# A change to a kernel

A Trainium2 kernel in Tile. Each change is traced through the code before it is run; then its result is given, and at the end why.

## The inputs

From the reference program:

~~~python
D_MODEL = 1024
BATCH = 1
SEQ = 1024
DEPTH = 1
GRID_W = 64
EPS = 1e-6
ATTN_HEADS = 8
ATTN_KV_HEADS = 2
ATTN_HEAD_DIM = 64
ATTN_WIDTH = ATTN_HEADS * ATTN_HEAD_DIM
KV_WIDTH = ATTN_KV_HEADS * ATTN_HEAD_DIM
Q_BLOCK = 128
ROPE_THETA = 10000.0
MLSTM_HEADS = 4
MLSTM_HEAD_DIM = 128
MLSTM_WIDTH = MLSTM_HEADS * MLSTM_HEAD_DIM
MLSTM_CHUNK = 64
CONV_WIDTH = 5
N_GATES = 4 * MLSTM_HEADS
FORGET_BIAS_LO = 3.0
FORGET_BIAS_HI = 6.0
MIX_WIDTH = ATTN_WIDTH + MLSTM_WIDTH
IN_PROJ_WIDTH = ATTN_WIDTH + 2 * KV_WIDTH + 4 * MLSTM_WIDTH + N_GATES
FFN_HIDDEN = 256 * ((8 * D_MODEL + 3 * 256 - 1) // (3 * 256))
HEAD_DIM = 64
MIX_WIDTH_2 = D_MODEL
FOX_HEADS = (MIX_WIDTH_2 // 2) // HEAD_DIM
SWA_Q_HEADS = (MIX_WIDTH_2 // 2) // HEAD_DIM
SWA_KV_HEADS = 2
SWA_GROUP = SWA_Q_HEADS // SWA_KV_HEADS
WINDOW = 128
RMS_EPS = 1e-6
FOX_W = FOX_HEADS * HEAD_DIM
SWA_W = SWA_Q_HEADS * HEAD_DIM
SWA_KV_W = SWA_KV_HEADS * HEAD_DIM
_drawn_inputs = setup_inputs
def setup_inputs(seed=0):
    out = dict(first_inputs(seed))
    for name, value in second_inputs(seed + 1).items():
        if name != "x":
            out[name + "_2"] = value
    return out
def setup_inputs(seed=0):
    import zlib
    import numpy as np
    out = dict(_drawn_inputs(seed))
    spreads = {}
    factors = {'norm_mix_g': 8.0,
     'q_norm_g': 8.0,
     'k_norm_g': 8.0,
     'conv_b': 200.0,
     'mlstm_norm_g': 33.208,
     'norm_ffn_g': 3.961,
     'final_norm_g': 8.108,
     'sinks_2': 64.0,
     'b_ada_2': 5.733,
     'g_pre_2': 3.399,
     'g_post_2': 13.622}
    for name, (base, spread) in spreads.items():
        noise = np.random.default_rng([zlib.crc32(name.encode()), seed]).standard_normal(out[name].shape)
        drawn = base * np.exp(spread * noise) if base else spread * noise
        out[name] = jnp.asarray(drawn.astype(out[name].dtype))
    for name, factor in factors.items():
        out[name] = (out[name] * factor).astype(out[name].dtype)
    return out
~~~

## The kernel

This version passes the check below. Parts that the changes do not touch are left out, as marked.

~~~python
import math
from contextlib import ExitStack
import numpy as np
import concourse.bass as bass
import concourse.tile as tile
from concourse import mybir
F32 = mybir.dt.float32
F32R = mybir.dt.float32r
BF16 = mybir.dt.bfloat16
I32 = mybir.dt.int32
AF = mybir.ActivationFunctionType
ALU = mybir.AluOpType
# ... lines 13 to 15 left out
P = 128
D = 1024
S = 1024
NT = S // P
NK = D // P
# ... lines 21 to 29 left out
SX = 'B'
NPT = 6
FOXBANKS = dict(A=2, B=2, C=1, O=1)
FOXBANKS2 = dict(A=2, B=3, O=1)
PROGRAM = ("z4 z5 q0 z0 L0 S00 S01 S02 S03 S04 S05 S06 S07 F00 F01 F02 F03 z6 z7 q1 z1 L1 S10 S11 S12 S13 S14 S15 S16 S17 "
           "F10 F11 F12 F13 q2 z2 L2 q3 z3 B F20 F21 F22 F23 L3 F30 F31 F32 F33")
YORDER = (4, 5, 0, 1, 6, 7, 2, 3)
class Kernel:
    def __init__(self, tc, ins, out):
        self.tc, self.nc, self.i, self.out = tc, tc.nc, ins, out
    def dbg(self, name, ap):
        if name in DIAG:
            self.nc.sync.dma_start(DIAG[name], ap)
    def pool(self, name, bufs=1, space=None, side=None):
        kw = {"name": name, "bufs": bufs}
        if space is not None:
            kw["space"] = space
        else:
            kw["side"] = side or "right"
            kw["reuse_waits"] = "tile"
        return self.tc.tile_pool(**kw)
    def store(self, dst, src):
        getattr(self.nc, STQ).dma_start(dst, src)
    def raw(self):
        return self.wp.tile([P, 1056], F32, name="wr", tag="wr", bufs=2)
# ... lines 55 to 63 left out
            hi, lo = (self.w2.tile([P, 1056], F32R, name=x, tag=x, bufs=4) for x in ("vh", "vl"))
# ... lines 65 to 76 left out
    def mm3(self, ps, l, r, first, last):
        mm = self.nc.tensor.matmul
        mm(ps, l[0], r[0], start=first, stop=False)
        mm(ps, l[0], r[1], start=False, stop=False)
        mm(ps, l[1], r[0], start=False, stop=last)
    def banks(self, **n):
        self.pst.close()
        self.pn = n
        self.pp = self.pst.enter_context(self.tc.tile_pool(name="ps_" + "".join(n), bufs=1, space=PSUM, reuse_waits="tile"))
    def ps(self, tag):
        return self.pp.tile([P, 1024 if tag == "A" else 512], F32, name="ps" + tag, tag=tag, bufs=self.pn[tag])
    def psA(self):
        return self.ps("A")
    def psB(self):
        return self.ps("B")
    def psC(self):
        return self.ps("C")
    def rstd(self, pool, ss, n, scale, tag):
        nc = self.nc
        t = pool.tile([P, n], F32, name=f"rs_{tag}", tag=f"rs_{tag}", bufs=2)
        nc.gpsimd.tensor_scalar(t, ss, scale, EPS, op0=ALU.mult, op1=ALU.add)
        nc.gpsimd.tensor_tensor(t, t, self.mhalf[:, 0:1].to_broadcast([P, n]), op=ALU.pow)
        return t
    def run(self):
        nc, tc = self.nc, self.tc
        with ExitStack() as st:
            e = st.enter_context
            self.cp = e(self.pool("const", side="left"))
            self.wp = e(self.pool("w", side="left"))
            self.left = e(ExitStack())
            self.right = e(ExitStack())
# ... lines 108 to 114 stand in the diff
            self.block2()
    def constants(self):
        nc, cp = self.nc, self.cp
        c = lambda n, name, dt=F32: cp.tile([P, n], dt, name=name)
        self.ident = c(P, "ident")
        nc.gpsimd.memset(self.ident, 0.0)
        nc.gpsimd.affine_select(out=self.ident, in_=self.ident, pattern=[[-1, P]], compare_op=ALU.not_equal,
                                fill=1.0, base=0, channel_multiplier=1)
        self.identr = c(P, "identr", F32R)
# ... lines 124 to 144 left out
    def cond(self, name):
        nc = self.nc
        t = self.cp.tile([P, NK], F32, name="cond_" + name)
# ... lines 148 to 150 left out
    def mod_sum(self, pool, cond, src, c0, n, tags, acc_tag):
        nc = self.nc
        acc = pool.tile([P, n], F32, name="acc", tag=acc_tag[0], bufs=acc_tag[1])
        for k in range(NK):
            tag, bufs = tags[k % len(tags)]
            w = pool.tile([P, n], F32, name="wa", tag=tag, bufs=bufs)
            nc.sync.dma_start(w, src[k * P:(k + 1) * P, c0:c0 + n])
            if k == 0:
                nc.vector.tensor_scalar(acc, w, cond[:, 0:1], None, op0=ALU.mult)
            else:
                nc.vector.scalar_tensor_tensor(acc, w, cond[:, k:k + 1], acc, op0=ALU.mult, op1=ALU.add)
        return acc
    def mod_col(self, pool, cond, src, j, bias, n=512, tags=(("wa", 4),), acc_tag=("acc", 2)):
        nc = self.nc
        col = self.cp.tile([P, NK], F32, name=f"mod{j}_{src.tensor.name}")
        m = n // P
        for h in range(D // n):
            acc = self.mod_sum(pool, cond, src, j * D + h * n, n, tags, acc_tag)
            ps = self.ps(self.mt)
            for k in range(m):
                nc.tensor.matmul(ps[:, k:k + 1], acc[:, k * P:(k + 1) * P], self.ones[:, 0:1], start=True, stop=True)
            nc.vector.tensor_add(col[:, m * h:m * h + m], ps[:, :m], bias[:, j * NK + m * h:j * NK + m * h + m])
        return col
    def mod_row(self, pool, cond, src, j, bias_src, n=512, tags=(("wa", 4),), acc_tag=("acc", 2), row_pool=None, row_tag="mb"):
        nc = self.nc
        d = self.dp.tile([1, D], F32, name=f"drow{j}_{src.tensor.name}")
        for h in range(D // n):
            acc = self.mod_sum(pool, cond, src, j * D + h * n, n, tags, acc_tag)
            for q in range(0, n, 512):
                c = slice(h * n + q, h * n + q + 512)
                ps = self.ps(self.mt)
                nc.tensor.matmul(ps[0:1, :], self.ones[:, 0:1], acc[:, q:q + 512], start=True, stop=True)
                b = (row_pool or pool).tile([1, D], F32, name="mb", tag=row_tag, bufs=1)[:, :512]
                nc.sync.dma_start(b, bias_src[0:1, j * D + c.start:j * D + c.stop])
                nc.vector.tensor_add(b, ps[0:1, :], b)
                self.store(d[:, c], b)
        return d
    def gcol(self, name, sc):
        nc = self.nc
        t = self.cp.tile([P, NK], F32, name="G_" + name)
        nc.sync.dma_start(t, self.i[name])
        nc.vector.scalar_tensor_tensor(t, sc, 1.0, t, op0=ALU.add, op1=ALU.mult)
        return t
    def h_tiles(self, ks=range(NK), halves=range(2)):
        mk = lambda n: self.hp.tile([P, 512], F32R, name=n, tag="h", bufs=self.hbufs)
        return {(x, k): (mk(f"hh{x}{k}"), mk(f"hl{x}{k}")) for x in halves for k in ks}
    def sumsq(self, pool, x, scale=1.0):
        nc = self.nc
        junk = pool.tile([P, D], F32, name="junk", tag="junk", bufs=1)
        ss = pool.tile([P, 1], F32, name="ss", tag="ss", bufs=2)
        nc.scalar.activation(junk, x, AF.Square, accum_out=ss)
        return ss
# ... lines 203 to 209 stand in the diff
            nc.scalar.activation(f, ps, AF.Identity, scale=G[:, k:k + 1], bias=sh[:, k:k + 1])
            hi, lo = hT[t4, k]
            nc.vector.tensor_copy(hi, f)
            nc.vector.tensor_sub(lo, f, hi.bitcast(F32))
    def proj_tok(self, hT, groups, t):
        c = slice(t % 4 * P, (t % 4 + 1) * P)
        for k in range(NK):
            l = [x[:, c] for x in hT[t // 4, k]]
            mm = self.nc.tensor.matmul
# ... lines 219 to 221 left out
            for ps, r in groups:
                mm(ps, l[1], r[k][0], start=False, stop=(k == NK - 1))
    def proj_T(self, hT, page, half, ps, width=P):
        for k in range(NK):
            s = slice(k * width, (k + 1) * width)
            self.mm3(ps, (page[0][:, s], page[1][:, s]), hT[half, k], k == 0, k == NK - 1)
    def pages_tok(self, src, per, width, wide=True):
        r = []
        for p in range(src.shape[0]):
            hi, lo = self.page(src[p], per * width, wide=wide if wide is not None else p >= 2)
            for q in range(per):
                s = slice(q * width, (q + 1) * width)
                r.append((hi[:, s], lo[:, s]))
        return r
    def block1(self):
# ... lines 237 to 241 left out
        hT = self.h_tiles()
        with self.pool("p0") as p0:
            xs = [p0.tile([P, D], F32, name="x0", tag="x0", bufs=4) for t in range(NT)]
            def norm(t):
                x = xs[t]
                nc.sync.dma_start(x, i["x"][t * P:(t + 1) * P, :])
                ss = self.sumsq(p0, x)
                r = self.rstd(p0, ss, 1, 1.0 / D, "n")
                nc.vector.tensor_scalar(x, x, r[:, 0:1], None, op0=ALU.mult)
            sc1 = self.mod_col(p0, cond, i["w_ada"], 1, bada, tags=(("wa", 12),))
            for t in range(4):
                norm(t)
            sh1 = self.mod_col(p0, cond, i["w_ada"], 0, bada, tags=(("wa", 12),))
            G1 = self.gcol("norm_mix_g", sc1)
            self.to_hT(p0, xs[:4], 0, G1, sh1, hT)
            for t in range(4, 8):
                norm(t)
            self.to_hT(p0, xs[4:], 1, G1, sh1, hT)
        self.dbg("hT0", hT[0, 0][0].bitcast(F32))
        self.banks(X=2, B=2, C=2, F=2)
        for n in "XXBBCCFF":
            self.ps(n)
        self.mt = self.st = "F"
        with self.pool("mem") as self.pe, self.pool("mem2") as p:
            for n, b in (("W", 3), ("st", 1), ("yq1", 1), ("yk1", 1), ("yq0", 1), ("yk0", 1)):
                self.pe.tile([P, D], F32, name=n, tag=n, bufs=b)
# ... lines 268 to 275 left out
            kw = {"n": D, "tags": (("Mb", 3), ("hsum", 2)), "acc_tag": ("og", 3)}
            g1_d = self.mod_row(p, cond, i["w_ada"], 2, i["b_ada"], row_pool=self.pe, row_tag="st", **kw)
            sc2 = self.mod_col(p, cond, i["w_ada"], 4, bada, **kw)
            sh2 = self.mod_col(p, cond, i["w_ada"], 3, bada, **kw)
            g2_d = self.mod_row(p, cond, i["w_ada"], 5, i["b_ada"], row_pool=self.pe, row_tag="st", **kw)
# ... lines 281 to 283 left out
            for h in range(5):
# ... lines 285 to 294 left out
                if h in (2, 3):
                    for n in "qk":
                        self.pe.tile([P, D], F32, name="done", tag=f"y{n}{h % 2}", bufs=1)
                if prev:
                    ym_d.append(self.mem_end(p, prev, og[h - 1]))
                prev = cur
        with self.pool("a1p") as p:
            for n, w in (("stk", 1024), ("xn8", 512), ("yr8", 512), ("yr28", 512), ("sq8", 512)):
                p.tile([P, w], F32, name=n, tag=n, bufs=1 if n == "sq8" else 2)
            q_d, k_d, v1_d = self.qkv1(p, hT)
        self.left.close()
        self.hp, self.hbufs = self.left.enter_context(self.pool("h2", side="left")), 32
        self.banks(A=2, B=3, O=1)
# ... lines 308 to 317 stand in the diff
        v_d = self.dp.tile([4, P, NT, P], F32, name="v_d")
        gb = p.tile([P, NT, 16], F32, name="gb")
        gbias = p.tile([P, 16], F32, name="gbias")
        nc.sync.dma_start(gbias, i["gate_b"].to_broadcast([P, 16]))
        w = self.pages_tok(i["w_vg"], 2, 528)
        for t in range(NT):
            for half in range(2):
                ps = self.psC()
                c = slice(half * 264, (half + 1) * 264)
# ... lines 327 to 331 left out
                self.store(v_d[2 * half:2 * half + 2, :, t, :].rearrange("h p d -> p h d"), v)
        return v_d, gb
    def proj_ogate(self, p, hT, ng, h):
        nc = self.nc
        page = self.page(self.i["w_o"][h], 1024)
        og = p.tile([P, S], F32, name="og", tag="og", bufs=3)
        for half in range(2):
# ... lines 339 to 343 left out
    def conv_pair(self, p, hT, cw, h):
        nc = self.nc
        r = []
        for n in (2 * h, 2 * h + 1):
            page = self.page(self.i["w_qk"][n], 1024)
            xp = self.pe.tile([P, S + 64], F32, name="xp", tag="xp", bufs=1)[:, :S + 4]
            nc.vector.memset(xp[:, 0:2], 0.0)
            nc.vector.memset(xp[:, S + 2:], 0.0)
# ... lines 352 to 355 left out
            y = self.pe.tile([P, S], F32, name="y", tag="y" + "qk"[n % 2] + str(h % 2), bufs=1)
            nc.scalar.activation(y, xp[:, 0:S], AF.Identity, scale=cw[:, n, 0:1], bias=cw[:, n, 5:6])
            for j in range(1, 5):
                nc.vector.scalar_tensor_tensor(y, xp[:, j:j + S], cw[:, n, j:j + 1], y, op0=ALU.mult, op1=ALU.add)
            t = xp[:, 0:S]
            nc.scalar.activation(t, y, AF.Tanh)
            nc.vector.scalar_tensor_tensor(y, t, 1.0, y, op0=ALU.add, op1=ALU.mult)
            self.dbg(f"conv{n}", y[:, :512])
            r.append(y)
# ... lines 365 to 384 left out
    def mem_gates(self, p, gb):
# ... lines 386 to 393 left out
        ps = self.psB()
# ... lines 395 to 401 left out
        for d in range(2):
# ... lines 403 to 406 left out
            step = self.w2.tile([4, 1056], F32, name="step", tag="vh", bufs=4)[:, :S]
            nc.gpsimd.memset(step, 0.0)
            sv = step.rearrange("p (c t) -> p c t", t=P)
            X = self.w2.tile([4, 1056], F32, name="X", tag="vl", bufs=4)
            M = X[:, 0:S]
            Mv = M.rearrange("p (c t) -> p c t", t=P)
            mc, mL = X[:, S:S + 8], X[:, S + 8:S + 16]
            src, dst = (slice(0, NT - 1), slice(1, NT)) if d == 0 else (slice(1, NT), slice(0, NT - 1))
            nc.vector.tensor_copy(sv[:, dst, 0 if d == 0 else P - 1], gp[0:4, src])
            for half in range(2):
                ps = self.psB()
# ... lines 418 to 421 left out
            r, q = (M, step) if d == 0 else (M[:, ::-1], step[:, ::-1])
# ... lines 423 to 426 left out
            self.store(md[d], X[:, :1040])
            Xs.append(M)
        Mcol = self.psB()
# ... lines 430 to 436 left out
        for d in range(2):
            for h in range(4):
                nc.sync.dma_start(mm[:, d, h, :], md[d][h:h + 1, S:S + 16].to_broadcast([P, 16]))
# ... lines 440 to 447 left out
        for n, v in (("b", b), ("acol", a), ("fl", fl), ("ws", ws)):
            self.dbg("g_" + n, v)
        return {"a": a, "fl": fl, "ws": ws, "mm": mm, "dec": dec, "md": md}
    def mem_start(self, p, h, qk, v_d, g):
# ... lines 452 to 458 left out
        for half in range(2):
            ps = self.psB()
# ... lines 461 to 464 left out
        kw = [self.w2.tile([P, 1056], F32, name="kw", tag="vh", bufs=4)[:, :S].rearrange("p (c t) -> p c t", t=P) for d in range(2)]
        for half in range(2):
            ps = self.psB()
            for c in range(4):
                nc.tensor.transpose(ps[:, c * P:(c + 1) * P], k3[:, half * 4 + c, :], self.ident)
            for d in range(2):
                for c in range(4):
                    cc = half * 4 + c
                    nc.scalar.activation(kw[d][:, cc, :], ps[:, c * P:(c + 1) * P], AF.Copy, scale=col[d]("ws")[:, cc:cc + 1])
        return {"h": h, "q3": q3, "v1": v1, "col": col, "st": st, "kw": kw, "W": {}, "qw": {}, "C": {}}
    def mem_prep(self, p, m, d, g):
        nc = self.nc
        h, v1, col, kw = m["h"], m["v1"], m["col"], m["kw"]
        Mb = p.tile([P, NT, P], F32, name="Mb", tag="Mb", bufs=3)
        getattr(nc, MBQ).dma_start(Mb, g["md"][d][h:h + 1, 0:S].rearrange("o (c t) -> o c t", t=P).to_broadcast([P, NT, P]))
# ... lines 480 to 490 left out
        for n in range(0, NT - 1, 3):
            ps = self.ps(SX)
            cs = order[n:min(n + 3, NT - 1)]
            for x, c in enumerate(cs):
                nc.tensor.matmul(ps[:, x * 129:(x + 1) * 129], kw[d][:, c, :], v1[:, c, :], start=True, stop=True)
# ... lines 496 to 535 left out
    def mem_end(self, p, m, og):
        nc = self.nc
        h, hsum = m["h"], m["hsum"]
        self.dbg(f"hsum{h}", hsum)
# ... lines 540 to 543 left out
        r = self.rstd(p, ss, NT, 1.0 / P, "m")
        nc.vector.tensor_tensor(hsum, hsum, r.unsqueeze(2).to_broadcast([P, NT, P]), op=ALU.mult)
        ym = self.dp.tile([2, P, S], F32, name=f"ym_d{h}")
        hi = hsum.rearrange("p c t -> p (c t)")
        for half in range(2):
# ... lines 549 to 554 left out
        self.store(ym[0], hi)
        self.store(ym[1], og)
        self.dbg(f"ymem{h}", hi)
        return ym
    def rope_tile(self, p, ps, n, tab, r, half):
# ... lines 560 to 569 left out
        nc.vector.tensor_tensor(v3(y), v3(xn), tab[:, 0:1, :].to_broadcast([P, n, 64]), op=ALU.mult)
        y2 = p.tile([P, w], F32, name=f"yr2{n}", bufs=2 if n == 8 else 1)
        na = 32 // half
        for a in range(na):
            sw = lambda ap: ap[:, :w].rearrange("p (h a b c) -> p h a b c", a=na, b=2, c=half)[:, :, a]
            tb = tab[:, 1:2, a * 2 * half:(a + 1) * 2 * half].rearrange("p o (b c) -> p o b c", c=half)
# ... lines 576 to 578 left out
    def q_stack(self, p, y, q_d, t, scale=1.0):
# ... lines 580 to 583 left out
        for half in range(2):
# ... lines 585 to 590 left out
            self.store(q_d[half * 4:half * 4 + 4, :, t * P:(t + 1) * P].rearrange("h p t -> p h t"), o)
    def k_stack(self, p, y, k_d, t):
# ... lines 593 to 602 left out
        self.store(k_d[:, :, t * P:(t + 1) * P].rearrange("h p t -> p h t"), o)
    def qkv1(self, p, hT):
        nc, i, dp = self.nc, self.i, self.dp
        q_d = dp.tile([8, P, S], F32, name="q_d")
        k_d = dp.tile([4, P, S], F32, name="k_d")
        v_d = dp.tile([P, NT, 256], F32, name="v1_d")
        if True:
# ... lines 610 to 616 left out
            for which in (1, 0):
                w = self.pages_tok(i["w_q"], 2, 512, None) if which == 0 else self.pages_tok(i["w_kv"], 4, 256, False)
                nh = 8 if which == 0 else 2
                n = nh * 64
                for t in range(NT):
                    ps = self.psC()
                    self.proj_tok(hT, [(ps if which == 0 else ps[:, :256], w)], t)
# ... lines 624 to 627 left out
                    r = self.rstd(p, ss[:, :nh], nh, 1.0 / 64, f"a{which}")
                    tab = p.tile([P, 2, 64], F32, name="tab", bufs=2)
                    nc.sync.dma_start(tab, i["rope1"][t])
                    nc.gpsimd.tensor_tensor(tab, tab, gk if which else gq, op=ALU.mult)
                    y = self.rope_tile(p, ps, nh, tab, r, 16)
                    if which == 0:
                        self.q_stack(p, y, q_d, t)
                    else:
# ... lines 636 to 638 left out
                        self.store(v_d[:, t, :], v.rearrange("p j d -> p (j d)").bitcast(F32))
        return q_d, k_d, v_d
    def attn1(self, p, q_d, k_d, v_d, ym_d):
        nc = self.nc
        V = p.tile([P, NT, 2, P], F32R, name="V1")
        nc.gpsimd.dma_start(V.rearrange("p t j d -> p t (j d)"), v_d.bitcast(F32R))
        yT = {}
        for hp in range(4):
# ... lines 647 to 653 left out
            yT.update(y)
            for qp in range(4):
                O = []
                for x in range(2):
# ... lines 658 to 668 left out
                    O.append(self.pv(pt, NT, NT, lambda kt: V[:, kt, j, :]))
# ... lines 670 to 673 left out
            self.dbg(f"yT{hp}", y[0, hp][0][:, :256].bitcast(F32))
        for h in range(4):
            y = self.h_tiles(ks=[4 + h])
            yT.update(y)
            for half in range(2):
                for x in range(2):
                    nc.gpsimd.dma_start(y[half, 4 + h][x], ym_d[h][x][:, half * 512:(half + 1) * 512].bitcast(F32R))
        return yT
    def rope2_tables(self, p):
        nc, i = self.nc, self.i
        pi_ = p.tile([P, NT], I32, name="pos_i")
        nc.sync.dma_start(pi_, i["positions_2"])
        pos = p.tile([P, NT], F32, name="pos")
# ... lines 687 to 696 stand in the diff
            u = 2.0 ** (math.floor(math.log2(rest)) - 6)
            parts.append(math.floor(rest / u) * u)
            rest -= parts[-1]
        parts.append(rest)
        big = 12582912.0
        for w in range(2):
            nc.vector.tensor_scalar(kk, ang, 1 / two_pi, 0.0 if w == 0 else 0.25, op0=ALU.mult, op1=ALU.add)
            nc.vector.tensor_scalar(kk, kk, big, big, op0=ALU.add, op1=ALU.subtract)
            for n, c in enumerate(parts):
                nc.vector.scalar_tensor_tensor(r, kk, -c, ang if n == 0 else r, op0=ALU.mult, op1=ALU.add)
            if w == 1:
                nc.vector.tensor_scalar(r, r, math.pi / 2, None, op0=ALU.add)
            nc.vector.tensor_scalar(r, r, 3.1415925, -3.1415925, op0=ALU.min, op1=ALU.max)
            if w == 0:
                nc.scalar.activation(tab[:, :, 1, 32:], r, AF.Sin)
                nc.vector.tensor_scalar(tab[:, :, 1, 0:32], tab[:, :, 1, 32:], -1.0, None, op0=ALU.mult)
            else:
                nc.scalar.activation(tab[:, :, 0, 0:32], r, AF.Sin)
                nc.vector.tensor_copy(tab[:, :, 0, 32:], tab[:, :, 0, 0:32])
        self.rope2_d = self.dp.tile([NT, P, P], F32, name="rope2_d")
        self.store(self.rope2_d.rearrange("t p n -> p t n"), tab.rearrange("p t x d -> p t (x d)"))
        self.dbg("rope2", tab)
    def load_r(self, p, ds, tag, bufs=2):
        r = []
        for x, d in enumerate(ds):
            t = p.tile([P, S], F32R, name=f"{tag}{x}", tag=tag, bufs=bufs)
            self.nc.gpsimd.dma_start(t, d.bitcast(F32R))
            r.append(t)
# ... lines 725 to 727 left out
    def soft(self, p, s, nm, n, u, pt, scale=1.0):
        nc = self.nc
        w = n * P
        pr = s if scale < 0 else p.tile([P, S], F32, name="pr", tag="pr", bufs=3)
# ... lines 732 to 735 left out
        for k0 in range(0, n, 4):
            m = min(4, n - k0)
            ps = self.psB()
# ... lines 739 to 742 left out
    def pv(self, pt, n0, n1, V):
        nc = self.nc
        o = self.ps("O")
        for kt in range(n1):
            c = slice(0 if kt < n0 else P, 256)
            for x in range(2):
                nc.tensor.matmul(o[:, c], V(kt), pt[x][kt // 4][:, kt % 4, c], start=(kt == 0 and x == 0), stop=(kt == n1 - 1 and x == 1))
# ... lines 750 to 752 left out
        f = p.tile([P, 256], F32, name="of", tag="of", bufs=2)
# ... lines 754 to 758 left out
    def row(self, p, src, name):
        t = p.tile([P, D], F32, name=name)
        self.nc.sync.dma_start(t, src.to_broadcast([P, D]))
        return t
    def out_groups(self, p, yT, src, post, korder=range(NK)):
        mm = self.nc.tensor.matmul
        w = []
        for ch in range(2):
            for q in range(4):
                hi, lo = self.page(src[ch][q], 1024, wide=2 <= ch * 4 + q < 6, own=p if ch * 4 + q >= 6 else None)
# ... lines 769 to 793 stand in the diff
        xp = self.xst.enter_context(self.pool("x2"))
        self.x2 = [xp.tile([P, D], F32, name=f"x2_{t}") for t in range(NT)]
        hT = {}
        with self.pool("o1") as p:
            g1 = self.row(p, g1_d, "g1")
            for t in range(NT):
                nc.sync.dma_start(self.x2[t], i["x"][t * P:(t + 1) * P, :])
            xh = []
            G2 = self.gcol("norm_ffn_g", sc2)
            def post(t, c, ps):
                m = p.tile([P, 512], F32, name="mix", bufs=2)
                nc.vector.tensor_mul(m, ps, g1[:, c])
                x = self.x2[t]
                nc.vector.tensor_add(x[:, c], x[:, c], m)
                if c.stop == D:
                    self.dbg(f"x2_{t}", x)
                    ss = self.sumsq(p, x)
                    r = self.rstd(p, ss, 1, 1.0 / D, "n")
                    n = p.tile([P, D], F32, name="xh", bufs=4)
                    nc.vector.tensor_scalar(n, x, r[:, 0:1], None, op0=ALU.mult)
                    xh.append(n)
                    if t % 4 == 3:
                        hT.update(self.h_tiles(halves=[t // 4]))
                        self.to_hT(p, xh[-4:], t // 4, G2, sh2, hT)
            self.out_groups(p, yT, i["w_out"], post)
        return hT
# ... lines 820 to 831 stand in the diff
            def load(f):
                return self.page(i["w_gate"][f], 1024, wide=True), self.page(i["w_up"][f], 1024)
            def group(g):
                fs = (2 * g, 2 * g + 1)
                out = [[p.tile([P, S], F32R, name=f"f{x}", tag="f", bufs=8) for x in "hl"] for f in fs]
                if g == 0:
                    w = [load(f) for f in fs]
                    for half in range(2):
                        for x in range(2):
# ... lines 841 to 847 left out
            def down(g, fo):
                n = len(fo)
                w = [self.page(i["w_down"][2 * g + x], 1024, g2, wide=True) for x in range(n)]
                for t in range(NT):
# ... lines 852 to 857 left out
                                s = slice(half * 512, (half + 1) * 512)
                                nc.tensor.matmul(ps[:, s], l[a], w[x][b][:, s], start=first, stop=last)
                    nc.vector.tensor_add(self.x2[t], self.x2[t], ps)
            prev = None
            for g in range(NF // 2):
                fo = group(g)
                if g == NF // 2 - 1:
                    down(g - 1, prev + fo)
                elif prev is not None:
# ... lines 867 to 879 stand in the diff
        nc, i, dp = self.nc, self.i, self.dp
        x_d = dp.tile([NT, P, D], F32, name="x_d")
        self.left.close()
        V = self.left.enter_context(self.pool("v2", side="left")).tile([P, NT, 2, P], F32R, name="V2")
        hst = ExitStack()
# ... lines 885 to 912 stand in the diff
        self.y_d = [dp.tile([P, 2, S], F32, name=f"y_d{c}") for c in range(8)]
        self.z_d = [dp.tile([P, S], F32, name=f"z_d{c}") for c in range(8)]
        self.npt = NPT
        self.banks(**FOXBANKS)
        with ExitStack() as st:
            e = st.enter_context
            bg = e(self.pool("bg2"))
            with self.pool("fox") as p:
                nb = p.tile([P, P], BF16, name="nband")
                nc.vector.tensor_scalar(nb, self.band[:, P:], -1.0, None, op0=ALU.mult)
                sinks = self.swa_sinks(p)
                for w in PROGRAM.split():
# ... lines 925 to 929 left out
                    elif w == "B":
                        self.banks(**FOXBANKS2)
                    elif w[0] == "L":
                        self.fox_load(p, n[0], qf_d, kf_d, vf_d, c_d)
                    elif w[0] == "F":
                        self.fox_step(p, n[0], n[1], nb)
                    else:
                        self.swa_block(p, n[1], n[0], qs_d, ks_d, V, sinks)
        hst.close()
        self.hp = self.left.enter_context(self.pool("h4", side="left"))
        yT = {}
        for n in YORDER:
            y = self.hp.tile([P, 2, S], F32R, name=f"y{n}")
            nc.gpsimd.dma_start(y, self.y_d[n].bitcast(F32R))
            for half in range(2):
                yT[half, n] = [y[:, a, half * 512:(half + 1) * 512] for a in range(2)]
            self.dbg(f"fox{n}", y[:, 0, :512].bitcast(F32))
        self.banks(A=2, B=4)
        self.w2 = self.right.enter_context(self.pool("w2b"))
        self.out2(yT, x_d)
    def proj_vf(self, p, hT):
        nc, i = self.nc, self.i
        vf_d = self.dp.tile([8, P, NT, P], F32, name="vf_d")
        c_d = self.dp.tile([8, S], F32, name="c_d")
        w = self.pages_tok(i["w_vf"], 2, 520)
        fl = p.tile([P, NT, 8], F32, name="fl2")
        fb = p.tile([P, 8], F32, name="fb2")
        nc.sync.dma_start(fb, i["b_fgate_2"].to_broadcast([P, 8]))
        for t in range(NT):
            ab = self.psA()
            a, b = ab[:, :512], ab[:, 512:]
            self.proj_tok(hT, [(a[:, :256], [(x[:, :256], y[:, :256]) for x, y in w]),
                               (b[:, :264], [(x[:, 256:], y[:, 256:]) for x, y in w])], t)
            vs = p.tile([P, 8, P], F32R, name="vs", bufs=2)
            for x, ps in enumerate((a, b)):
                self.split(vs[:, 4 * x:4 * x + 4, 0:64], vs[:, 4 * x:4 * x + 4, 64:],
                           ps[:, :256].rearrange("p (h d) -> p h d", d=64), 0.5)
            self.store(vf_d[:, :, t, :].rearrange("h p d -> p h d"), vs.bitcast(F32))
            nc.vector.tensor_add(fl[:, t, :], b[:, 256:264], fb)
        lf = p.tile([P, 64], F32, name="lf2")
        self.log_sigmoid(p, lf, fl.rearrange("p t h -> p (t h)"), 64, "f")
        rows = p.tile([8, S], F32, name="frow")
        for half in range(2):
            ps = self.ps(self.mt)
            for c in range(4):
                t = half * 4 + c
                nc.tensor.transpose(ps[0:8, c * P:(c + 1) * P], lf[:, t * 8:(t + 1) * 8], self.ident)
            nc.scalar.activation(rows[:, half * 512:(half + 1) * 512], ps[0:8, :], AF.Copy)
        nc.vector.tensor_tensor_scan(rows, self.ones[0:8, 0:1].to_broadcast([8, S]), rows, 0.0, op0=ALU.mult, op1=ALU.add)
        self.store(c_d, rows)
        self.dbg("cum", rows)
        return vf_d, c_d
    def qkv2(self, p, hT, V):
# ... lines 983 to 989 stand in the diff
            for t in range(NT):
                ps = self.psC()
                self.proj_tok(hT, [(ps if which == 0 else ps[:, :256], w)], t)
                tab = p.tile([P, 2, 64], F32, name="tab", bufs=2)
                nc.sync.dma_start(tab.rearrange("p x d -> p (x d)"), self.rope2_d[t])
                y = self.rope_tile(p, ps, nh, tab, None, 32)
                if which == 0:
                    self.q_stack(p, y, qs_d, t, QS)
# ... lines 998 to 1004 stand in the diff
            page = self.page(self.i["w_zqk"][8 + 2 * hp + m], 1024)
            for half in range(2):
                ps = self.psC()
                self.proj_T(hT, page, half, ps)
                cs = slice(half * 512, (half + 1) * 512)
                hi = p.tile([P, 512], F32R, name="shi", bufs=2)
                lo = p.tile([P, 512], F32R, name="slo", bufs=2)
                self.split(hi, lo, ps, -QS if m == 0 else 1.0)
                hf, lf = hi.bitcast(F32), lo.bitcast(F32)
                for x in range(2):
                    h = 2 * hp + x
                    r = slice(x * 64, (x + 1) * 64)
                    if m == 0:
                        self.store(qf_d[h][0:64, cs], hf[r, :])
                        self.store(qf_d[h][64:P, cs], lf[r, :])
                    else:
                        for a, v in ((0, hf), (1, lf)):
                            for b in range(2):
                                self.store(kf_d[h, a][b * 64:(b + 1) * 64, cs], v[r, :])
    def proj_z(self, p, hT, c, dst):
        nc = self.nc
        page = self.page(self.i["w_zqk"][c], 1024)
        for half in range(2):
# ... lines 1028 to 1032 left out
            self.store(dst[:, half * 512:(half + 1) * 512], z)
    def fox_load(self, p, hp, qf_d, kf_d, vf_d, c_d):
        nc = self.nc
        T = lambda name, n, dt=F32R: p.tile([P] + n, dt, name=name, tag=name, bufs=2)
        q, k, v, cb = ([T(*a) for _ in range(2)] for a in (("q", [S]), ("k", [2, S]), ("vf", [NT, P]), ("cb", [S], F32)))
        for x in range(2):
# ... lines 1039 to 1041 left out
            nc.gpsimd.dma_start(v[x], vf_d[h].bitcast(F32R))
            nc.sync.dma_start(cb[x], c_d[h:h + 1, :].to_broadcast([P, S]))
        self.fox = q, k, v, cb
    def fox_step(self, p, hp, qp, nb):
# ... lines 1046 to 1051 left out
        for x in range(2):
            pt = self.pt_tiles(p, 2 * qp + 2)
            for u in range(2):
# ... lines 1055 to 1065 left out
                sp = p.tile([P, S], F32, name="sp", tag="sp", bufs=3)
# ... lines 1067 to 1070 left out
            O.append(self.pv(pt, 2 * qp + 1, 2 * qp + 2, lambda kt: v[x][:, kt, :]))
# ... lines 1072 to 1075 left out
        for a in range(2):
            self.store(self.y_d[hp][:, a, cs], yy[a].bitcast(F32))
# ... lines 1078 to 1084 left out
    def swa_block(self, p, b, j, qs_d, ks_d, V, sinks):
# ... lines 1086 to 1092 left out
        nc.gpsimd.dma_start(q, qs_d[4 * j:4 * j + 4, :, c].rearrange("h p t -> p h t").bitcast(F32R))
        k = p.tile([P, 2, 256], F32R, name="sk", tag="sk", bufs=2)
        nc.gpsimd.dma_start(k[:, :, :w], ks_d[2 * j:2 * j + 2, :, (b - 1 + first) * P:(b + 1) * P].rearrange("x p t -> p x t").bitcast(F32R))
# ... lines 1096 to 1119 left out
        for kt in range(n):
            ps = self.psB()
# ... lines 1122 to 1124 left out
            for a in range(2):
                nc.tensor.matmul(o, V[:, b - 1 + first + kt, j, :], pt[a][:, kt, :], start=(kt == 0 and a == 0), stop=(kt == n - 1 and a == 1))
# ... lines 1127 to 1135 left out
        for a in range(2):
            for x in range(2):
                self.store(self.y_d[4 + 2 * j + x][:, a, c], yy[a][:, x, :].bitcast(F32))
    def out2(self, yT, x_d):
        nc, i = self.nc, self.i
        with self.pool("o2") as p:
            gp = self.row(p, self.gate_d, "gate")
            gpo = self.row(p, i["g_post_2"], "gpost")
            nc.vector.tensor_mul(gp, gp, gpo)
            ys = [p.tile([P, D], F32, name=f"y_{t}") for t in range(NT)]
            s2 = p.tile([P, 2, NT], F32, name="s2")
            def post(t, c, ps):
                ch = c.start // 512
                j = p.tile([P, 512], F32, name="jk", bufs=1)
                nc.scalar.activation(j, ps, AF.Square, accum_out=s2[:, ch, t:t + 1])
                nc.vector.tensor_copy(ys[t][:, c], ps)
                if ch == 1:
                    x = p.tile([P, D], F32, name="xo", bufs=2)
                    nc.sync.dma_start(x, x_d[t])
                    ss = p.tile([P, 1], F32, name="ssy", bufs=2)
                    nc.vector.tensor_add(ss, s2[:, 0, t:t + 1], s2[:, 1, t:t + 1])
                    r = self.rstd(p, ss, 1, 1.0 / D, "n")
                    nc.vector.scalar_tensor_tensor(ys[t], ys[t], r[:, 0:1], gp, op0=ALU.mult, op1=ALU.mult)
                    nc.vector.tensor_add(ys[t], ys[t], x)
                    self.store(self.out[t * P:(t + 1) * P, :], ys[t])
            self.out_groups(p, yT, i["w_out_2"], post, YORDER)
def arrays_of(v):
    A = np.ascontiguousarray
    f = {n: np.asarray(a) for n, a in v.items()}
    chunks = lambda w: A(w.reshape(NK, P, -1, P).transpose(2, 1, 0, 3).reshape(-1, P, D))
    tok = lambda w, per: A(w.reshape(NK // per, per, P, -1).transpose(0, 2, 1, 3).reshape(NK // per, P, -1))
    cols = lambda b: A(b.reshape(-1, P).T)
    r = {}
    r["x"] = A(f["x"].reshape(S, D))
    r["c"], r["c_2"] = cols(f["c"]), cols(f["c_2"])
    for n in ("w_ada", "w_ada_2"):
        r[n] = A(f[n][0])
    for n in ("b_ada", "b_ada_2"):
        r[n] = A(f[n].reshape(1, -1))
        r[n + "_c"] = cols(f[n])
    for n in ("norm_mix_g", "norm_ffn_g", "g_pre_2", "mlstm_norm_g"):
        r[n] = cols(f[n])
    for n in ("q_norm_g", "k_norm_g", "gate_b", "final_norm_g", "b_fgate_2", "sinks_2", "g_post_2"):
        r[n] = A(f[n].reshape(1, -1))
# ... lines 1180 to 1182 left out
    r["w_qk"] = A(qk[[0, 4, 1, 5, 2, 6, 3, 7]])
# ... lines 1184 to 1186 left out
    r["conv"] = A(cw[:, [0, 4, 1, 5, 2, 6, 3, 7]].transpose(2, 1, 0))
    for n in ("w_out", "w_out_2"):
        r[n] = A(np.stack([tok(f[n][0][:, h * 512:(h + 1) * 512], 2) for h in range(2)]))
    r["w_gate"], r["w_up"] = chunks(f["w_gate"][0]), chunks(f["w_up"][0])
    r["w_down"] = A(f["w_down"].reshape(NF, P, D))
# ... lines 1192 to 1198 left out
    r["w_zqk"] = A(np.concatenate([chunks(za), chunks(zb), np.stack([q, k], 1).reshape(8, P, D)], 0))
    r["positions_2"] = A(f["positions_2"].reshape(NT, P).T)
    t = np.arange(S)
    fr = (np.float32(10000.0) ** (-np.arange(0, 32, 2, dtype=np.float32) / np.float32(32))).astype(np.float32)
    tab = np.zeros((S, 2, 2, 2, 16), np.float32)
    for a, p in enumerate((t // 64, t % 64)):
        ang = (p.astype(np.float32)[:, None] * fr[None]).astype(np.float64)
        tab[:, 0, a] = np.cos(ang)[:, None]
        tab[:, 1, a, 0], tab[:, 1, a, 1] = -np.sin(ang), np.sin(ang)
    r["rope1"] = A(tab.reshape(NT, P, 2, 64))
    r["freq2"] = (np.float32(10000.0) ** (-np.arange(32, dtype=np.float32) / np.float32(32))).astype(np.float32).reshape(1, 32)
    return r
def kernel(**inputs):
# ... lines 1212 to 1219 left out
    out = nc.dram_tensor("out_0_dram", (S, D), F32, kind="ExternalOutput").ap()
# ... lines 1221 to 1223 left out
    return r.results[0]["out_0_dram"].reshape(1, S, D)
~~~

## The check

Each version is built for the chip and then run in the instruction-level simulator with its race detector on. The run must end, and the outputs must be finite and agree with the reference within bounds. A version can fail by a data race, a semaphore race, a deadlock, NaN or inf, wrong values, a read of memory that it has not written, or a refusal by the build. The simulator fills memory that was never written with NaN and refuses most reads of bytes that still belong to an earlier tile. Tile gives a tile its slot at its first write; tiles of one tag take their slots in the order in which the code first writes them, while other ready work may be reordered; a deadlock over slots is found when the kernel is built.

## Change 1, to the kernel above

~~~diff
--- before.py
+++ after.py
@@ -108,7 +108,7 @@
             self.w2 = self.right.enter_context(self.pool("w2"))
             self.pst = e(ExitStack())
             self.banks(B=3, C=4, M=1)
-            self.mt = "M"
+            self.mt, self.tt = "M", "B"
             self.dp = e(self.pool("dram", space=DRAM))
             self.constants()
             self.block1()
@@ -203,7 +203,7 @@
     def to_hT(self, pool, xh, t4, G, sh, hT):
         nc = self.nc
         for k in range(NK):
-            ps = self.psB()
+            ps = self.ps(self.tt)
             for q in range(4):
                 nc.tensor.transpose(ps[:, q * P:(q + 1) * P], xh[q][:, k * P:(k + 1) * P], self.ident)
             f = pool.tile([P, 512], F32, name="hf", tag="hf", bufs=2)
@@ -308,10 +308,11 @@
         self.npt = 8
         with self.pool("a1") as p:
             yT = self.attn1(p, q_d, k_d, v1_d, ym_d)
-        self.banks(A=2, B=4)
+        self.banks(A=2, B=2, T=2)
+        self.tt = "T"
         hT = self.out1(yT, g1_d, sc2, sh2)
         self.banks(A=2, B=3, M=1)
-        self.mt = "M"
+        self.mt, self.tt = "M", "B"
         self.ffn(hT, g2_d)
     def proj_vg(self, p, hT):
         nc, i = self.nc, self.i
@@ -687,10 +688,9 @@
         nc.vector.tensor_copy(pos, pi_)
         fr = p.tile([P, 32], F32, name="freq")
         nc.sync.dma_start(fr, i["freq2"].to_broadcast([P, 32]))
-        t = lambda n: p.tile([P, NT, 32], F32, name=n)
-        ang, kk, r = t("ang"), t("kk"), t("rr")
+        ang, kk, r = p.tile([P, 4, NT, 32], F32, name="ang", tag="acc", bufs=1).rearrange("p n t f -> n p t f")[0:3]
         nc.vector.tensor_tensor(ang, pos.unsqueeze(2).to_broadcast([P, NT, 32]), fr.unsqueeze(1).to_broadcast([P, NT, 32]), op=ALU.mult)
-        tab = p.tile([P, NT, 2, 64], F32, name="tab2")
+        tab = p.tile([P, NT, 2, 64], F32, name="tab2", tag="wa", bufs=1)
         two_pi, parts = 2 * math.pi, []
         rest = two_pi
         for q in range(4):
@@ -769,25 +769,23 @@
                 for x in range(2):
                     w.append((hi[:, x * 512:(x + 1) * 512], lo[:, x * 512:(x + 1) * 512]))
         c = [slice(0, 512), slice(512, 1024)]
-        for ch in range(2):
-            if ch == 0:
-                ps = [self.psB() for _ in range(4)]
-            else:
+        for half, ch in ((0, 0), (0, 1), (1, 0), (1, 1)):
+            if (half, ch) == (0, 0):
                 a, b = self.psA(), self.psA()
                 ps = [a[:, c[0]], a[:, c[1]], b[:, c[0]], b[:, c[1]]]
-            for k in korder:
+                for k in korder:
+                    for t in range(4):
+                        l = [x[:, t * P:(t + 1) * P] for x in yT[half, k]]
+                        self.mm3(ps[t], l, w[ch * NK + k], k == korder[0], k == korder[-1])
                 for t in range(4):
-                    l = [x[:, t * P:(t + 1) * P] for x in yT[0, k]]
-                    self.mm3(ps[t], l, w[ch * NK + k], k == korder[0], k == korder[-1])
-            for t in range(4):
-                post(t, c[ch], ps[t])
-        for t in range(4):
-            for ch in range(2):
-                ps = self.psB()
-                for k in korder:
-                    l = [x[:, t * P:(t + 1) * P] for x in yT[1, k]]
-                    self.mm3(ps, l, w[ch * NK + k], k == korder[0], k == korder[-1])
-                post(4 + t, c[ch], ps)
+                    post(t, c[ch], ps[t])
+            else:
+                for t in range(4):
+                    ps = self.psB()
+                    for k in korder:
+                        l = [x[:, t * P:(t + 1) * P] for x in yT[half, k]]
+                        self.mm3(ps, l, w[ch * NK + k], k == korder[0], k == korder[-1])
+                    post(half * 4 + t, c[ch], ps)
     def out1(self, yT, g1_d, sc2, sh2):
         nc, i = self.nc, self.i
         self.xst = ExitStack()
@@ -820,12 +818,14 @@
     def ffn(self, hT, g2_d):
         nc, i = self.nc, self.i
         with self.pool("ffn") as p:
+            for n, w, x in (("f", S, 8), ("sl", 512, 2)):
+                p.tile([P, w], F32, name=n, tag=n, bufs=x)
             g2 = self.row(p, g2_d, "g2")
             def up(f, pages, half, out):
                 a, b = self.psB(), self.psB()
                 self.proj_T(hT, pages[0], half, a)
                 self.proj_T(hT, pages[1], half, b)
-                s = p.tile([P, 512], F32, name="sl", bufs=2)
+                s = p.tile([P, 512], F32, name="sl", tag="sl", bufs=2)
                 nc.scalar.activation(s, a, AF.Silu)
                 nc.vector.tensor_mul(s, s, b)
                 self.split(out[0][:, half * 512:(half + 1) * 512], out[1][:, half * 512:(half + 1) * 512], s)
@@ -867,13 +867,14 @@
                     down(g - 1, prev)
                 prev = fo
                 if g == 1:
-                    kw = {"tags": (("wa", 2),), "acc_tag": ("acc", 1)}
+                    kw = {"n": D, "tags": (("wa", 1),), "acc_tag": ("acc", 1)}
                     c2 = self.cond("c_2")
                     b2 = self.cp.tile([P, 24], F32, name="bada2")
                     nc.sync.dma_start(b2, i["b_ada_2_c"])
                     self.sc_b = self.mod_col(p, c2, i["w_ada_2"], 1, b2, **kw)
                     self.sh_b = self.mod_col(p, c2, i["w_ada_2"], 0, b2, **kw)
-                    self.gate_d = self.mod_row(p, c2, i["w_ada_2"], 2, i["b_ada_2"], **kw)
+                    self.rope2_tables(p)
+                    self.gate_d = self.mod_row(p, c2, i["w_ada_2"], 2, i["b_ada_2"], row_pool=p, row_tag="wa", **kw)
         for t in range(NT):
             self.dbg(f"x3_{t}", self.x2[t])
     def block2(self):
@@ -885,28 +886,28 @@
         self.hp, self.hbufs = hst.enter_context(self.pool("h3", side="left")), 32
         hT = {}
         with self.pool("n2") as p:
+            p.tile([P, 512], F32, name="hf", tag="hf", bufs=2)
+            G = self.gcol("g_pre_2", self.sc_b)
             fg = self.row(p, i["final_norm_g"], "fg")
-            G = self.gcol("g_pre_2", self.sc_b)
-            xh = []
             for t in range(NT):
                 x = self.x2[t]
                 r = self.rstd(p, self.sumsq(p, x), 1, 1.0 / D, "n")
-                nc.vector.scalar_tensor_tensor(x, x, r[:, 0:1], fg, op0=ALU.mult, op1=ALU.mult)
-                self.store(x_d[t], x)
-                self.dbg(f"x4_{t}", x)
-                r = self.rstd(p, self.sumsq(p, x), 1, 1.0 / D, "n")
-                n = p.tile([P, D], F32, name="xh", bufs=4)
-                nc.vector.tensor_scalar(n, x, r[:, 0:1], None, op0=ALU.mult)
-                xh.append(n)
+                x4 = p.tile([P, D], F32, name="x4", tag="x4", bufs=3)
+                nc.vector.scalar_tensor_tensor(x4, x, r[:, 0:1], fg, op0=ALU.mult, op1=ALU.mult)
+                self.store(x_d[t], x4)
+                self.dbg(f"x4_{t}", x4)
+                r = self.rstd(p, self.sumsq(p, x4), 1, 1.0 / D, "n")
+                nc.vector.tensor_scalar(x, x4, r[:, 0:1], None, op0=ALU.mult)
                 if t % 4 == 3:
                     hT.update(self.h_tiles(halves=[t // 4]))
-                    self.to_hT(p, xh[-4:], t // 4, G, self.sh_b, hT)
+                    self.to_hT(p, self.x2[t - 3:t + 1], t // 4, G, self.sh_b, hT)
         self.xst.close()
         self.banks(A=1, B=3, C=2, M=1)
+        for n in "BBBACCM":
+            self.ps(n)
         with self.pool("b2p") as p:
-            vf_d, c_d = self.proj_vf(p, hT)
             self.st = "B"
-            qs_d, ks_d = self.qkv2(p, hT, V)
+            qs_d, ks_d, vf_d, c_d = self.qkv2(p, hT, V)
         self.right.close()
         qf_d = dp.tile([8, P, S], F32, name="qf_d")
         kf_d = dp.tile([8, 2, P, S], F32, name="kf_d")
@@ -983,7 +984,6 @@
         nc, i = self.nc, self.i
         qs_d = self.dp.tile([8, P, S], F32, name="qs_d")
         ks_d = self.dp.tile([4, P, S], F32, name="ks_d")
-        self.rope2_tables(p)
         for which in (1, 0):
             w = self.pages_tok(i["w_qs"], 2, 512) if which == 0 else self.pages_tok(i["w_kvs"], 4, 256, False)
             nh = 8 if which == 0 else 2
@@ -998,7 +998,9 @@
                 else:
                     self.k_stack(p, y, ks_d, t)
                     self.split(V[:, t, :, 0:64], V[:, t, :, 64:128], ps[:, 128:256].rearrange("p (j d) -> p j d", d=64), 0.5)
-        return qs_d, ks_d
+            if which:
+                vf_d, c_d = self.proj_vf(p, hT)
+        return qs_d, ks_d, vf_d, c_d
     def proj_qkf(self, p, hT, hp, qf_d, kf_d):
         nc = self.nc
         for m in range(2):
~~~

### Trace

1. Hunks, in order.
 - `run`: `self.tt = "B"` is added beside `self.mt`.
 - `to_hT`: the transpose bank comes from `self.ps(self.tt)`.
 - `block1` tail: PSUM becomes A=2, B=2, T=2 with `tt = "T"` for `out1`, then A=2, B=3, M=1 with `tt = "B"`.
 - `rope2_tables`: `ang, kk, r` are three of the four parts of a tile of tag `acc`; `tab2` gets tag `wa`.
 - `out_groups`: the order becomes (half, ch) = (0,0), (0,1), (1,0), (1,1). Only the first runs k outermost, in the A tiles.
 - `ffn`: tags `f` and `sl` are named first. The modulation uses n=D with one `wa` and one `acc`. `rope2_tables(p)` moves here, and the gate row uses tag `wa`.
 - `block2`: a new tile `x4` (bufs 3); the normalised value goes back into `self.x2[t]`; `xh` is gone; PSUM tags are named first.
 - `qkv2`: it calls `proj_vf` after the `which == 1` trip and returns four values.

2. PSUM counts. A is 1024 F32, two 2 KiB banks; the other tags take one. For `out1`, 2·2+2+2 = 8. For the FFN, 4+3+1 = 8. For `b2p`, A=1, B=3, C=2, M=1 gives 2+3+2+1 = 8, unchanged. `for n in "BBBACCM"` names only existing tags, each as often as its count. `out2` keeps A=2, B=4. All fit in 8.

3. Does every `to_hT` find its tag? In `p0` the banks are B=3, C=4, M=1 and `tt` is "B". In `out1` they are A, B, T and `tt` is "T". In `n2` the banks are still the FFN's A, B, M, and `tt` went back to "B" before `ffn`. Each tag exists. `out1` calls `gcol` and `sumsq`, neither of which uses `self.mt`.

4. `out_groups`, first trip (0,0). `a, b = self.psA(), self.psA()` give four one-bank halves. k runs outermost and each half sees `start` once, at `korder[0]`. The Trainium skill's PSUM page says that the flag clears `has_written` over the whole 2 KiB bank on the quadrants written, so these four open groups, each with its own `start` on all 128 partitions, need four banks. They have them. The posts then read columns 0:512 of t 0..3.
 - Trip (0,1): t = 0..3, one B tile each, `w[8 + k]`, 24 matmuls, then `post(t, c[1], ps)`.
 - Trips (1,0) and (1,1): `yT[1, k]`, post index 4+t.
 - All 16 (t, ch) pairs appear once, and ch 0 of a t precedes its ch 1. So `out1`'s test `c.stop == D` sees a complete row, and `out2` reads `s2[:, 0, t:t+1]` after ch 0 wrote it.

5. Can the `h` slots in `out1` lock? `yT` holds 8·2·2 = 32 tiles of tag `h`, and `hbufs` is 32. The first new `h_tiles(halves=[0])` needs 16 slots at t=3 of trip (0,1). By then every matmul that reads `yT[0, k]` has been written: trips (0,0) and (0,1) are the only readers. Sixteen slots can therefore come free without later work. At t=7 of (1,1) the same holds for `yT[1, k]`. The transposes take T, whose two slots come back through the ACT read into `hf` and no longer compete with the two B slots. `xh` has bufs 4: t=4's first write waits for `to_hT` of tiles 0..3, written earlier. No cycle is left.

6. `mod_col` with n=1024. `D // n` is 1 and m is 8, so the matmuls write `ps[:, 0:1]` to `ps[:, 7:8]` from `acc[:, 0:128]` to `acc[:, 896:1024]`. The bias slice is `j*8 : j*8+8` of 24 columns. `col` is [P, 8], filled fully. `wa` has one slot: w0 is loaded and read into `acc`, w1 then loads, up to w7. Every reader precedes the next writer, so this costs time only.

7. Rope tables in the FFN pool. The `acc` tile has 4·8·32 = 1024 elements, as large as the modulation's `acc`. `tab2` has 8·2·64 = 1024, as large as `wa`. First writes: `ang` waits for `sh_b`'s matmuls to leave `acc`; `tab` waits for `sh_b`'s w7 to be read. Both are earlier work. In the gate row, w0 waits for the store of `tab`, and `acc` waits for the last Sin, which reads `r`. No wait points forward.

8. Are the three views legal? `rearrange("p n t f -> n p t f")[0:3]` puts the partition second, and each unpacked item drops n. That leaves [P, 8, 32] with partition first, t stepping 32 and f stepping 1 within the row. The SBUF page's rule that partitions come from dim 0 alone is kept for every operand issued. The three items lie at elements 0, 256 and 512, disjoint; the fourth quarter is neither written nor read. `ang` is written first, then `kk`, then `r` at n == 0. That an access pattern can be unpacked by Python iteration rests on the builder; no printed line shows it. This stays a small open risk.

9. `mod_row` with `row_tag="wa"`. h is 0 only. For q = 0 and 512, the row tile [1, D] takes the one `wa` slot after w7's reader; the bias DMA writes 512 elements, the add rewrites them and the store reads them. The second row tile waits for that store. `c` covers 0:512 and 512:1024, so `gate_d` is complete. Both M tiles come and go one at a time.

10. FFN space. Old: `wa` 2·2048, `acc` 2048, `mb` 4096, 10240 bytes. New: 4096 + 4096 + `pos_i` 32 + `pos` 32 + `freq` 128 = 8384. `f` and `sl` keep their counts and sizes. Growth is negative.

11. `n2`, trip t=0: `x4 = x·r·fg`, the store reads `x4`, `sumsq` reads `x4`, then `tensor_scalar(x, x4, r...)` overwrites `x2[0]`. Earlier readers of `x` are the first Square on ACT and the product on DVE; Tile tracks both through the tile. At t=3 the slice `self.x2[0:4]`, and at t=7 `self.x2[4:8]`, hold the normalised rows. Later use of the original `x2` value? `x_d` holds x4, and `out2` loads `x_d[t]`; only `xst.close()` follows. The fourth `x4` waits for the store and reads of the first, all earlier. 12 KiB replaces the 16 KiB of `xh`.

12. `qkv2` order. `which == 1` uses narrow pages (`False`); it reads `self.rope2_d[t]`, which the FFN stored in full. Then `proj_vf` takes 8/2 = 4 wide pages of 1040 columns, which fit the 1056-wide tiles and four slots. `which == 0` takes four wide pages again, whose writes wait for `proj_vf`'s matmuls, already written. `proj_vf` rebinds only its own `w`. The caller unpacks four values in the returned order. `self.st = "B"` now precedes `proj_vf`, whose printed body uses `psA` and `self.mt` = "M", both present; `log_sigmoid` is not printed. The rope scratch has left `b2p`, so its space shrinks.

13. The tiles named but never written (`f`, `sl`, `hf`, the PSUM tags) take no slot, since a slot comes with the first write. Nothing reads them.

14. Weighing. No race, cycle, unwritten read or wrong index was found. The riskiest new access is the in-place `x2[t]`, closed by `tensor_scalar(x, x4, ...)` coming after every reader of the old value and by `self.store(x_d[t], x4)` keeping the residual. The remaining doubt is the unpacking in step 8, a possible build refusal. The forecast is a pass.

Verdict before the run: it passes the check (chance of passing: 84 in 100).

### Result

The version passed the check.

## Why change 1 passed

A near version deadlocked:

~~~text
DeadlockException: Deadlock detected!
Tile mb_8038 (needed by I-8039, InstDMACopy from kernel.py::184) is waiting for a slot of tag 'acc' of pool 'ffn' (bufs=1); all of that tag's slots are held by acc_8011.
Tile psM_8042 (needed by I-8043, InstMatmult from kernel.py::182) is waiting for a slot of tag 'M' of pool 'ps_ABM' (bufs=1); all of that tag's slots are held by psM_8036.
Tile wr_12786 (needed by I-12787, InstDMACopy from kernel.py::58) is waiting for a slot of tag 'wr' (without tag= or offset=, a tile's tag is its name) of pool 'w' (bufs=2); all of that tag's slots are held by wr_12774, wr_12780.
[cut]
~~~

From that version to this one:

~~~diff
--- before.py
+++ after.py
@@ -875,5 +875,5 @@
                     self.sh_b = self.mod_col(p, c2, i["w_ada_2"], 0, b2, **kw)
                     self.rope2_tables(p)
-                    self.gate_d = self.mod_row(p, c2, i["w_ada_2"], 2, i["b_ada_2"], row_pool=p, row_tag="acc", **kw)
+                    self.gate_d = self.mod_row(p, c2, i["w_ada_2"], 2, i["b_ada_2"], row_pool=p, row_tag="wa", **kw)
         for t in range(NT):
             self.dbg(f"x3_{t}", self.x2[t])
~~~

The easiest place to break is the slot order in `mod_row`, now called with `n=D`. One `acc` tile feeds both trips, `acc[:, 0:512]` and `acc[:, 512:1024]`, and each trip writes a row tile `mb`. With `row_tag="acc"` and one slot, the first `mb` needs the slot of `acc`, which must stay until the second matmul has read it.

The near version's message shows this: `mb_8038` waits for tag `acc`, held by `acc_8011`, and `psM_8042` waits for `M`, held by `psM_8036`. By the code, `psM_8036` is released only after `tensor_add(b, ps[0:1, :], b)`, which needs `mb_8038`. The second matmul, I-8043, needs `psM_8042` and is the last reader of `acc_8011`. The wait on `wr_12786` is likely a consequence.

Here `row_tag="wa"` takes the slot of the last weight tile. Its only reader is the last `scalar_tensor_tensor` of `mod_sum`, traced before either matmul, so the first row tile waits only for earlier work. The second waits for the first one's store, also earlier. `acc` is left alone until both matmuls have read it.

The rule, from the code and the message: with one slot to a tag, a tile may wait for that slot only if the remaining readers and writers of the tile that holds it do not depend on the new tile.

The trace in hindsight. The forecast was right. Step 9 decided it: the row tile takes "the one `wa` slot after w7's reader", and the second waits for the first one's store. It did not add that `acc` stays live across both trips, which is what makes the tag choice matter. Recounted: 8 banks in each PSUM set checked, 16 (t, ch) pairs, 24 matmuls per tile, 10240 against 8384 bytes. The result settles step 8's doubt: the builder accepted the unpacked views of `ang, kk, r`. Step 12 rested on left-out lines for the page helper's narrow tiles and for `log_sigmoid`. What the chip does is not run.

To carry over. When a helper's temporary is moved onto a shared tag with one slot, check that the tile holding that slot has no reader later in the helper, across all trips of its inner loop.
